# A change to a kernel

A Trainium2 kernel in raw Bass. Each change is traced through the code before it is run; then its result is given, and at the end why.

## The inputs

From the reference program:

~~~python
D_MODEL = 1024
BATCH = 1
SEQ = 256
DEPTH = 2
HEAD_DIM = 64
MIX_WIDTH = D_MODEL
N_HEADS_A = (MIX_WIDTH // 2) // (2 * HEAD_DIM)
DV_A = 2 * HEAD_DIM
N_HEADS_B = (MIX_WIDTH // 2) // HEAD_DIM
DILATED_PATTERNS = ((128, 1), (512, 4), (2048, 16))
N_HEADS_C = (MIX_WIDTH // 2) // HEAD_DIM
MOBA_BLOCK = 256
MOBA_TOPK = 3
MOBA_Q_CHUNK = 16
N_HEADS_D = (MIX_WIDTH // 2) // HEAD_DIM
FORGET_BIAS_INIT = 4.0
Q_BLOCK = 128
NUM_BUCKETS = 32
MAX_DISTANCE = 128
N_BIAS_HEADS = max(N_HEADS_A + N_HEADS_B, N_HEADS_C)
D_FF = -(-8 * D_MODEL // (3 * 256)) * 256
LN_EPS = 1e-5
DEEPNORM_ALPHA = (2 * DEPTH) ** 0.25
DEEPNORM_BETA = (8 * DEPTH) ** -0.25
ATTN_SCALE = HEAD_DIM ** -0.5
AB_SIZES = [N_HEADS_A * 2 * HEAD_DIM, N_HEADS_A * 2 * HEAD_DIM, N_HEADS_A * DV_A,
            N_HEADS_B * HEAD_DIM, N_HEADS_B * HEAD_DIM, N_HEADS_B * HEAD_DIM]
CD_SIZES = [N_HEADS_C * HEAD_DIM] * 3 + [N_HEADS_D * HEAD_DIM] * 3 + [N_HEADS_D]
IN_AB = sum(AB_SIZES)
def setup_inputs(seed=0):
    out = dict(first_inputs(seed))
    for name, value in second_inputs(seed + 1).items():
        if name != "x":
            out[name + "_2"] = value
    return out
def setup_inputs(seed=0):
    import zlib
    import numpy as np
    out = dict(_drawn_inputs(seed))
    spreads = {}
    factors = {'b_ada': 2.987,
     'diff_subln_g': 8.0,
     'forget_b': 24.696,
     'ssd_conv_b_2': 3.359,
     's5_a_re_2': 64.0,
     's5_b_re_2': 2.892,
     's5_b_im_2': 2.887,
     's5_c_re_2': 2.883,
     's5_c_im_2': 2.886,
     's5_b_glu_2': 8.0,
     'attn_q_norm_2': 8.0,
     'attn_k_norm_2': 8.0,
     'attn_rel_bias_2': 8.0,
     'pool_scale_2': 3.12}
    for name, (base, spread) in spreads.items():
        noise = np.random.default_rng([zlib.crc32(name.encode()), seed]).standard_normal(out[name].shape)
        drawn = base * np.exp(spread * noise) if base else spread * noise
        out[name] = jnp.asarray(drawn.astype(out[name].dtype))
    for name, factor in factors.items():
        out[name] = (out[name] * factor).astype(out[name].dtype)
    return out
~~~

## The kernel

This version passes the check below. Parts that the changes do not touch are left out, as marked.

~~~python
from contextlib import ExitStack
import numpy as np
import concourse.bass as bass
from concourse import mybir
F32 = mybir.dt.float32
F32R = mybir.dt.float32r
BF16 = mybir.dt.bfloat16
ACT = mybir.ActivationFunctionType
ALU = mybir.AluOpType
AX = mybir.AxisListType
P = 128
T = 256
TT = T // P
D = 1024
KC = D // P
# ... lines 16 to 19 left out
RING = 3
# ... lines 21 to 26 left out
LAMBDA_INIT = 0.2
# ... lines 28 to 61 left out
    add = np.stack([causal] * 4 + [dilated] * 8 + [causal] * 8).astype(np.float32)
# ... lines 63 to 68 left out
def build_program(nc, a, out):
    ctx = ExitStack()
    with ctx:
# ... lines 72 to 75 left out
        bank = [ctx.enter_context(nc.psum_tensor(f"bank{i}", [P, 512], F32)) for i in range(8)]
# ... lines 77 to 79 left out
        x = sb("x", [P, TT, D])
        t32 = sb("t32", [P, KC, T])
        hH = sb("hH", [P, KC, T], F32R)
        hL = sb("hL", [P, KC, T], F32R)
        mix = sb("mix", [P, 10368])
# ... lines 85 to 88 left out
        ones = sb("ones", [P, P])
# ... lines 90 to 92 left out
        adaC = sb("adaC", [P, 2, 32])
# ... lines 94 to 96 left out
        silc = sb("silc", [P, KC])
        wsmall = sb("wsmall", [P, 2, KC, 8])
# ... lines 99 to 105 left out
        nat = t32[:].rearrange("p k t -> p (k t)").rearrange("p (a n) -> p a n", a=TT)
# ... lines 107 to 114 left out
        qT = carve(mix, 0, KC, T)
        kT = carve(mix, 2048, KC, T)
        v = carve(mix, 4096, TT, D)
# ... lines 118 to 122 left out
        act = carve(mix, 512, 512)
        gsc = carve(mix, 1024, 512)
# ... lines 125 to 136 stand in the diff
        proj_evac = sem("proj_evac")
        ada_step = [sem(f"ada_step{i}") for i in range(2)]
        ada_mm = [sem(f"ada_mm{i}") for i in range(2)]
        ada_out = [sem(f"ada_out{i}") for i in range(2)]
# ... lines 141 to 153 left out
        def ev(name):
            if name not in events:
                events[name] = sem("e_" + name)
            return events[name]
# ... lines 158 to 181 left out
        HEADS = {
            "ab": [(h, 64 * m, 128 * h, 128, h, 128 * h) for h in range(4) for m in range(2)]
# ... lines 184 to 188 left out
        HEAD0 = {"ab": 0, "cd": 16, "odd": 32}
        FLIPS = {"ab": 6, "cd": 4, "odd": 4}
        FLIP_BANK = {"ab": 0, "cd": 0, "odd": 4}
# ... lines 192 to 196 left out
        FLIP0 = {"ab": 0, "cd": 6, "odd": 10}
# ... lines 198 to 200 left out
        ones_col = ones[:, 0:1]
# ... lines 202 to 208 left out
        lam = carve(small, 64, 8)
# ... lines 210 to 213 left out
        neg_lam = small[:, 138:139]
# ... lines 215 to 379 left out
        def even_act(act_e, A, step, transposed, upper_part):
            for k in range(4):
                act_e.wait_ge(ev("conv_done"), k + 1)
                xs = xbcT[:, 2 * k:2 * k + 2, :]
                A(xs, xs, ACT.Silu).then_inc(ev("xbc_silu"), 1)
            A(zn, zn, ACT.Silu).then_inc(ev("z_silu"), 1)
# ... lines 386 to 424 left out
        def even_dve(dve, step, split_py, transposed, lower_part):
            TTn, TS, STT = dve.tensor_tensor, dve.tensor_scalar, dve.scalar_tensor_tensor
# ... lines 427 to 429 left out
            def dt_logs():
# ... lines 431 to 433 left out
                STT(sp8[0], sp8[1], -1.0, sp8[1], ALU.mult, ALU.min).then_inc(ev("dt_abs"), 1)
# ... lines 435 to 481 left out
            for s in range(9):
                if s < 8:
# ... lines 484 to 490 left out
                    STT(w[:, 2 * P:3 * P], upper[:], c1, bc[:, P:T], ALU.subtract, ALU.add).then_inc(ev("arg_done"), 1)
# ... lines 492 to 511 left out
            dve.sem_inc(ev("ssd_done"), 1)
            dve.wait_ge(ev("mag_in"), 1)
            step(dve.memset(magT[:, :, 0:1], 0.0))
            for h in range(2):
# ... lines 516 to 518 left out
                mag = magT.rearrange("p n c -> p (n c)")[:, 512 * h:512 * h + 512]
# ... lines 520 to 526 left out
                dve.tensor_tensor_scan(z[:, 0, :], mag, z[:, 0, :], 0.0, ALU.mult, ALU.add).then_inc(ev("s5_lo"), 1)
                step(dve.tensor_tensor_scan(z[:, 1, :], mag, z[:, 1, :], 0.0, ALU.mult, ALU.add))
                TTn(w[:, 0, :], z[:, 1, :], c5, ALU.mult)
                STT(w[:, 1, :], z[:, 1, :], -1.0, s5, ALU.mult, ALU.mult).then_inc(ev("s5_mine"), 1)
# ... lines 531 to 577 left out
        def odd_dve(dve, step, split_py, transposed, lower_part, attention):
            TTn, TS = dve.tensor_tensor, dve.tensor_scalar
# ... lines 580 to 583 left out
            def head_norm(i, z):
                dve.wait_ge(ev("qk_std"), i + 1)
                step(dve.reciprocal(hstat[:, i, :], hstd[:, i, :]))
# ... lines 587 to 605 left out
            for b in range(2):
                last = TS(kT[:, 2 * b:2 * b + 2, :], bank[2 + b][:].rearrange("p (c t) -> p c t", c=2),
# ... lines 608 to 612 left out
            dve.sem_inc(nat_ready, 2)
# ... lines 614 to 618 left out
        def pooling(pool, step):
# ... lines 620 to 626 left out
            for g, (w, z) in enumerate(zip(POOL_WINDOWS, pooled)):
                step(pool.tensor_scalar(z[:, 16:T], z[:, 16:T], 1.0 / w, None, ALU.mult))
                step(pool.tensor_tensor(z[:, 0:16], z[:, 0:16], poolc[:, 16 * g:16 * g + 16], ALU.mult))
                pool.tensor_tensor(z, z, uTo[:, g, :], ALU.subtract).then_inc(ev("pooled"), 1)
        block = ctx.enter_context(nc.Block())
        @block.sync
        def _(sp):
            def unit(slot, n, src):
                sp.wait_ge(lo_ready, n + (LO0 - RING + 1))
                sp.dma_start(raw[:, slot, :].rearrange("p (k c) -> p k c", k=src.shape[1]), src)\
                    .then_inc(raw_full[slot], 16)
            def qkv(name, w):
                n0 = START[name]
                with sp.Fori(0, 2) as m:
                    with sp.Fori(0, 2) as j:
# ... lines 642 to 649 left out
            def ffn(name):
# ... lines 651 to 659 left out
                with sp.Fori(1, FC - 1) as i:
                    body(i)
                tail = (col_unit(wg, g0 + FF - UC), col_unit(wu, u0 + FF - UC), row_unit(wd, FF - 2 * UC), row_unit(wd, FF - UC))
# ... lines 663 to 680 stand in the diff
            qkv("cd", a["w_in_cd"][0])
            straight("o_cd", [row_unit(o_w["o_cd"], UC * u) for u in range(4)])
# ... lines 683 to 691 left out
            sp.wait_ge(ev("x_final"), 2)
            sp.dma_start(out[0].rearrange("(a p) d -> p a d", p=P), x[:]).then_inc(out_done, 16)
            sp.wait_ge(out_done, 16)
        @block.gpsimd
        def _(pool):
# ... lines 697 to 699 left out
            def ada(l, slot, c0, used):
                pool.wait_ge(ada_step[slot], used)
                pool.dma_start(ada_b[0:1, slot, :], a["b_ada"][l:l + 1, bass.ds(c0, 512)]).then_inc(ada_full[slot], 16)
                pool.dma_start(ada_raw[:, slot, :].rearrange("p (k c) -> p k c", k=KC),
                               a["w_ada"][l][:, bass.ds(c0, 512)].rearrange("(k p) c -> p k c", p=P))\
                    .then_inc(ada_full[slot], 16)
# ... lines 706 to 720 left out
            load(wsmall[:, 1], a["even_w_in_2"][0][:, 1536:1544].rearrange("(k p) c -> p k c", p=P), ev("narrow_in"))
            pool.wait_ge(ev("toep_rows"), 2)
# ... lines 723 to 729 stand in the diff
            ada(0, 1, 3072, 16)
            ada(0, 0, 2560, 24)
            for c in range(1, 4):
                ada(0, 1, 3072 + 512 * c, 16 + 8 * c)
            def load_ln(l, n):
                pool.dma_start(lnv[:, 0, :], a["ln_g"][l, n:n + 1, :].to_broadcast([P, D])).then_inc(ln_loaded, 16)
                pool.dma_start(lnv[:, 1, :], a["ln_b"][l, n:n + 1, :].to_broadcast([P, D])).then_inc(ln_loaded, 16)
            for l in range(2):
                pool.wait_ge(nat_ready, 2 * TR[("o_ab", "o_cd")[l]] + 2)
                load_ln(l, 0)
                if l == 0:
                    pool.dma_start(bias[:, 0:8, :], toep_tile(12, 8)).then_inc(toep_in, 16)
                    ada(0, 0, 5120, 32)
                    with pool.Fori(0, 2) as m:
                        with pool.Fori(0, 4) as j:
                            ada(1, 1, m * 3072 + j * 512, (m * 4 + j) * 8 + 48)
                    ada(0, 0, 5632, 40)
                pool.wait_ge(ln_used, 2 * l + 1)
                load_ln(l, 1)
                if l == 0:
                    with pool.Fori(0, 2) as m:
                        with pool.Fori(0, 2) as j:
                            ada(1, 0, m * 3072 + j * 512 + 2048, (m * 2 + j) * 8 + 48)
# ... lines 753 to 763 left out
            def complex_mul(dst, u, w, tmp):
                step(pool.tensor_tensor(tmp[0], u[0], w[0], ALU.mult))
                step(pool.tensor_tensor(tmp[1], u[1], w[1], ALU.mult))
                step(pool.tensor_tensor(dst[0], tmp[0], tmp[1], ALU.subtract))
# ... lines 768 to 774 left out
            co, si, mag = s5c[:, 0, :], s5c[:, 1, :], s5c[:, 4, :]
            step(pool.tensor_tensor(power(1)[0], mag, co, ALU.mult))
            step(pool.tensor_tensor(power(1)[1], mag, si, ALU.mult))
# ... lines 778 to 780 left out
            step(pool.tensor_tensor(tmp16[0], mag, mag, ALU.mult))
# ... lines 782 to 785 left out
            complex_mul(at(2), (co, si), (co, si), tmp16)
# ... lines 787 to 800 left out
            for j in range(CHUNK):
                k = CHUNK - 1 - j
                pr, pi = (z.unsqueeze(2).to_broadcast([P, 16, 16]) for z in power(k)) if k else (None, None)
                for ri, (one, two, op) in enumerate(((bb[:, 0], bb[:, 1], ALU.subtract), (bb[:, 1], bb[:, 0], ALU.add))):
# ... lines 805 to 853 left out
        def _(act_e):
# ... lines 855 to 862 left out
            def split_py(n):
                split(n % RING, n, n // RING + 1)
            def ada_evac(slot, cnt, gdst=None, cdst=None, b=None):
                act_e.wait_ge(ada_mm[slot], cnt + 2)
                if gdst is not None:
                    A(gdst, bank[b or 7][:], ACT.Copy, bias=1.0).then_inc(ada_out[slot], 1)
                else:
                    A(cdst, bank[b or (0, 3)[slot]][:, 0:4], ACT.Copy).then_inc(ada_out[slot], 1)
            def upper_part(name, g):
# ... lines 872 to 875 left out
                A(hH[:, 2 * g:2 * g + 2, :], t32[:, 2 * g:2 * g + 2, :], ACT.Copy).then_inc(th_ready, 1)
            def transposed(name, scale=None, offset=0.0, groups=4, direct=False):
                for g in range(groups):
                    if not direct:
                        if g % 2 == 0:
                            act_e.wait_ge(tr_done, TRD[name] + g + 2)
                            for c in (2 * g + 2, 2 * g + 3):
                                last = A(t32[:, c, :], bank[TURN_BANK[name] + 1 + g][:, (c % 2) * T:(c % 2) * T + T], ACT.Identity,
                                         scale=scale(c), bias=offset(c) if offset else 0.0)
                            last.then_inc(t32_odd, 1)
                        upper_part(name, g)
                        continue
                    act_e.wait_ge(tr_done, TRD[name] + g + 1)
                    for c in (2 * g, 2 * g + 1):
                        last = A(hH[:, c, :], bank[4 + g][:, (c % 2) * T:(c % 2) * T + T], ACT.Copy,
                                 scale=scale(c) if scale else 1.0)
                    last.then_inc(th_ready, 1)
            def mixer(name, o, l):
# ... lines 894 to 926 left out
                def ada_done(slot, cnt, b):
                    if slot == 0:
                        half, m = (cnt - 2) % 2, (cnt - 2) // 2 % 2
# ... lines 930 to 1019 left out
            def ffn(name, with_ada=False):
# ... lines 1021 to 1024 left out
                def silu(i):
                    act_e.wait_ge(act_mul, i + f) if not (isinstance(i, int) and i + f == 0) else None
                    if name in RFFN:
                        act_e.wait_ge(g_scaled, i + (11 * RFFN[name] + 1))
                        A(sil, gsc, ACT.Silu).then_inc(sil_done, 1)
                    else:
                        A(sil, bank[4][:], ACT.Silu).then_inc(sil_done, 1)
# ... lines 1032 to 1051 left out
                if with_ada:
                    with act_e.Fori(0, 2) as m:
                        with act_e.Fori(0, 4) as j:
                            b = m * 4 + j
                            body(b + 1)
                            ada_evac(1, b + 6, cdst=adaC[:, 1, bass.ds(b * 4, 4)], b=7)
                if with_ada:
                    body(9)
                    ada_evac(0, 4, gdst=gate1[:, 1, 0:512], b=6)
# ... lines 1061 to 1066 left out
                if with_ada:
                    ada_evac(0, 5, gdst=gate1[:, 1, 512:1024], b=6)
# ... lines 1069 to 1087 left out
            def rms_turned(name, scale, direct, early=None):
                square(name, 0)
                split_py(START[name] + 1 if early is None else early)
# ... lines 1091 to 1094 left out
                act_e.wait_ge(row_mm, RMS[name] + 1)
                A(rowR[:], bank[ROW_BANK[name]][:, ROW_AT[name]:ROW_AT[name] + T], ACT.Copy).then_inc(row_ready, 1)
            def load(dst, src):
# ... lines 1098 to 1103 stand in the diff
                n = int(np.prod(src.shape)) // P
                load(rows[at:at + n, :], src.rearrange("a (k p) -> (a k) p", p=P))
            load(rows[C_S5D:C_S5D + 4, :], a["s5_d_2"][0].rearrange("(m g) i -> m (g i)", m=4))
# ... lines 1107 to 1109 left out
            load(rowC[0:16, :], a["s5_a_re_2"][0].rearrange("(n g) p -> n (g p)", g=2))
            load(rowC[16:32, :], a["s5_a_im_2"][0].rearrange("(n g) p -> n (g p)", g=2))
# ... lines 1112 to 1138 stand in the diff
                if l == 1:
                    transposed(p, joined(0, 1), joined(8, 1))
# ... lines 1141 to 1196 left out
        def _(dve):
            step = Chain(dve, v_step)
            TTn, TS, STT = dve.tensor_tensor, dve.tensor_scalar, dve.scalar_tensor_tensor
            def split(slot, n):
# ... lines 1201 to 1203 left out
                TTn(wL[:, slot, :], raw[:, slot, :], wH[:, slot, :].bitcast(F32), ALU.subtract).then_inc(lo_ready, 1)
            def split_py(n):
                split(n % RING, n)
# ... lines 1207 to 1221 stand in the diff
                    dve.wait_ge(ada_full[slot], cnt * 32 - 32)
                    dve.wait_ge(ada_mm[slot], cnt + 1)
                acc = ada_acc[:, slot, :]
                for k in range(lo, hi):
                    if k:
                        dve.wait_ge(ada_step[slot], cnt * 8 + k)
                    STT(acc, ada_raw[:, slot, 512 * k:512 * k + 512], silc[:, k:k + 1], ada_b[:, slot, :] if k == 0 else acc,
                        ALU.mult, ALU.add).then_inc(ada_step[slot], 1)
            def lower_part(r, g):
                dve.wait_ge(th_ready, 4 * r + g + 1)
                TTn(hL[:, 2 * g:2 * g + 2, :], t32[:, 2 * g:2 * g + 2, :], hH[:, 2 * g:2 * g + 2, :].bitcast(F32),
                    ALU.subtract).then_inc(tl_ready, 1)
            def transposed(name, scale=None, offset=None, whole=True, groups=4, direct=False):
                r, base = TR[name], TRD[name]
                if direct:
                    for g in range(groups):
                        dve.wait_ge(th_ready, 4 * r + g + 1)
                        for c in (2 * g, 2 * g + 1):
                            src, upper_c = bank[4 + g][:, (c % 2) * T:(c % 2) * T + T], hH[:, c, :].bitcast(F32)
                            if scale:
                                last = STT(hL[:, c, :], src, scale(c), upper_c, ALU.mult, ALU.subtract)
                            else:
                                last = TTn(hL[:, c, :], src, upper_c, ALU.subtract)
                        last.then_inc(tl_ready, 1)
                    return
                if whole:
                    dve.wait_ge(tr_done, base + groups)
                for g in range(groups):
                    if g % 2 and groups == 4:
                        lower_part(r, g - 1)
                        continue
                    dve.wait_ge(tr_done, base + g + 1)
                    for c in (2 * g, 2 * g + 1):
                        src, dst = bank[TURN_BANK[name] + g][:, (c % 2) * T:(c % 2) * T + T], t32[:, c, :]
                        sc = scale(c) if scale else None
                        if offset:
                            last = TS(dst, src, sc, offset(c), ALU.mult, ALU.add)
                        elif sc is not None:
                            last = TS(dst, src, sc, None, ALU.mult)
                        else:
                            last = dve.tensor_copy(dst, src)
                    last.then_inc(t32_ready, 1)
                    if g:
                        lower_part(r, g - 1)
                lower_part(r, groups - 1)
            def mixer(name, o, l):
                n0, g0, heads = START[name], HEAD0[name], HEADS[name]
                def maxima(i):
                    g, b = g0 + i, heads[i][4]
                    dve.wait_ge(s_ready, g + 1)
                    if b is None:
# ... lines 1273 to 1282 left out
                def normalise(i):
# ... lines 1284 to 1286 left out
                    step(dve.reciprocal(rs[:, g % 4, :], sums[:, g % 4, :]))
                    second = l == 0 and i < 8 and i % 2 == 1
                    if second:
                        step(TS(rs[:, g % 4, :], rs[:, g % 4, :], neg_lam, None, ALU.mult))
                        dve.wait_ge(o_done, g)
                    for tt in range(TT):
                        src, dst = bank[3][:, tt * dv:tt * dv + dv], nat[:, tt, oc:oc + dv]
                        r = rs[:, g % 4, tt:tt + 1]
                        if second:
                            last = STT(dst, src, r, dst, ALU.mult, ALU.add)
                        else:
                            last = TS(dst, src, r, None, ALU.mult)
# ... lines 1299 to 1311 left out
                else:
                    dve.wait_ge(ev("fd_mm"), 1)
                    step(TS(F8[1], bank[7][0:8, 0:T], a8[:, 0:1], -1.0, ALU.add, ALU.mult))
                    STT(F8[0], F8[1], -1.0, F8[1], ALU.mult, ALU.min).then_inc(ev("fd_abs"), 1)
# ... lines 1316 to 1326 left out
                    TTn(F8L[:, 128:384], F8[3], F8H[:, 128:384].bitcast(F32), ALU.subtract).then_inc(ev("forget_lo"), 1)
                dve.wait_ge(flip_out, FLIP0[name] + FLIPS[name])
                for it in range(1, 5):
                    for i in range(4):
# ... lines 1331 to 1360 left out
                        else:
                            if i == 0:
                                split_py(n0 + 14)
                            elif i == 2:
                                split_py(n0 + 15)
                                if l == 0:
                                    dve.wait_ge(ada_out[1], 7)
# ... lines 1368 to 1375 left out
                dve.sem_inc(nat_ready, 2)
                dve.wait_ge(ada_out[0], (5, 11)[l])
# ... lines 1378 to 1406 left out
            def ffn(name, with_ada=False):
                n0, f = START[name], 11 * FFN[name]
                by_row = rowR[:].unsqueeze(1).to_broadcast([P, 2, T])
                halves = lambda z: z.rearrange("p (a t) -> p a t", a=2)
                def scaled(i, n):
                    if name in RFFN:
                        dve.wait_ge(unit_used, n + (USED0 + 1))
                        TTn(halves(gsc), halves(bank[4][:]), by_row, ALU.mult).then_inc(g_scaled, 1)
                def product(i, n):
                    dve.wait_ge(unit_used, n + (USED0 + 1))
                    up = bank[5][:]
                    if name in RFFN:
                        TTn(halves(usc), halves(bank[5][:]), by_row, ALU.mult).then_inc(u_scaled, 1)
# ... lines 1420 to 1424 left out
                def hidden(i, n):
                    product(i, n)
                    TTn(aL[:], halves(act), aH[:].bitcast(F32), ALU.subtract).then_inc(act_lo, 1)
# ... lines 1428 to 1446 left out
                if with_ada:
                    ada(0, 4)
                    body(9)
                    ada(0, 5)
# ... lines 1451 to 1456 left out
                TTn(hL[:, 0:2, :], halves(act), hH[:, 0:2, :].bitcast(F32), ALU.subtract).then_inc(act_lo, 1)
# ... lines 1458 to 1463 left out
            def layer_norm(e, gate, y):
                def gated(tt, h):
                    y_in(tt, h, y)
                    at = slice(512 * h, 512 * h + 512)
                    return TTn(nat[:, tt, at], bank[SUM_BANK[y] + 2 * tt + h][:], gate1[:, gate, at], ALU.mult)
# ... lines 1469 to 1472 left out
                def normalise(tt):
                    dve.wait_ge(std_ready, 2 * e + tt + 1)
                    step(dve.reciprocal(rstd[:, tt:tt + 1], std[:, tt:tt + 1]))
                    TS(x[:, tt, :], x[:, tt, :], mv[:, tt, 0:1], rstd[:, tt:tt + 1], ALU.subtract, ALU.mult).then_inc(nat_ready, 1)
                gated(0, 0)
                step(gated(0, 1))
                step(STT(x[:, 0, :], x[:, 0, :], ALPHA, nat[:, 0, :], ALU.mult, ALU.add))
# ... lines 1480 to 1482 left out
                for h in range(2):
                    at = slice(512 * h, 512 * h + 512)
                    step(gated(1, h))
                    step(STT(x[:, 1, at], x[:, 1, at], ALPHA, nat[:, 1, at], ALU.mult, ALU.add))
# ... lines 1487 to 1492 left out
            def affine(e):
# ... lines 1494 to 1501 left out
                dve.sem_inc(ln_used, 1)
            def residual(add, y, last=False):
                for tt in range(TT):
                    for h in range(2):
                        y_in(tt, h, y)
                        xs = x[:, tt, 512 * h:512 * h + 512]
                        ins = STT(xs, bank[2 * tt + h][:], add, xs, ALU.mult, ALU.add)
# ... lines 1509 to 1511 left out
            def row_scale(name):
                for tt in range(TT):
                    dve.wait_ge(ssq_ready, 2 * RMS[name] + tt + 1)
                    step(dve.reciprocal(rstd[:, tt:tt + 1], std[:, tt:tt + 1]))
                    TS(diag[:, tt, :], ident[:], rstd[:, tt:tt + 1], None, ALU.mult).then_inc(diag_ready, 1)
            def rms_turned(name, scale, direct):
                transposed(name, scale, direct=direct, whole=False)
                split_py(START[name] + 1)
                row_scale(name)
                split_py(START[name] + 2)
# ... lines 1522 to 1539 stand in the diff
            step(dve.memset(toepE[:, 383:384], 0.0))
            dve.tensor_copy(toepE[:, 128:383], relrow[:, 255:0:-1]).then_inc(ev("toep_rows"), 1)
            dve.tensor_tensor_reduce(out=lamrow[:, 0:64], in0=lamrow[:, 0:64], in1=lamrow[:, 64:128], scale=1.0,
# ... lines 1543 to 1559 stand in the diff
            step(TTn(th, dt, ai, ALU.mult))
            step(TS(t10, th, 1.0 / (2.0 * np.pi), ROUND_MAGIC, ALU.mult, ALU.add))
            step(TS(t10, t10, ROUND_MAGIC, None, ALU.subtract))
            step(STT(r, t10, -TWO_PI_PARTS[0], th, ALU.mult, ALU.add))
# ... lines 1564 to 1597 stand in the diff
                step(TTn(lnS[:, e, 0:8], lnC[:, 8 * e:8 * e + 8], sc, ALU.mult))
                step(TTn(lnS[:, e, 8:16], lnC[:, 32 + 8 * e:40 + 8 * e], sc, ALU.mult))
                step(TTn(lnS[:, e, 8:16], lnS[:, e, 8:16], sh, ALU.add))
# ... lines 1601 to 1603 left out
            def normed(e):
                name = LN_TR[e]
                transposed(name, lambda c: lnS[:, e, c:c + 1], lambda c: lnS[:, e, 8 + c:9 + c], whole=False)
# ... lines 1607 to 1611 left out
            for l, (p, o, f) in enumerate((("ab", "o_ab", "ff0"), ("cd", "o_cd", "ff1"))):
                if l == 1:
                    normed(1)
# ... lines 1615 to 1620 stand in the diff
                    dve.wait_ge(ada_out[1], 15)
                    join(1, 1, 0)
# ... lines 1623 to 1649 left out
        def _(pe):
            mm = pe.matmul
            def unit_in(slot, n):
                pe.wait_ge(lo_ready, n + (LO0 + 1))
                return (wH[:, slot, :].rearrange("p (k c) -> p k c", k=KC), wL[:, slot, :].rearrange("p (k c) -> p k c", k=KC))
            def cols_unit(slot, n, dst, name=None):
                H, L = unit_in(slot, n)
                for ft in range(2):
                    for k in range(KC):
# ... lines 1659 to 1661 left out
                        for i, (w, h) in enumerate(((wh, hH), (wh, hL), (wl, hH))):
                            last = mm(dst[:, ft * T:ft * T + T], w, h[:, k, :], start=(k == 0 and i == 0),
                                      stop=(k == KC - 1 and i == 2))
                last.then_inc(unit_used, 1)
            def toks_unit(slot, n, dst, name=None):
                H, L = unit_in(slot, n)
                for tt in range(TT):
                    for k in range(KC):
# ... lines 1670 to 1672 left out
                        for i, (h, w) in enumerate(((hh, H), (hh, L), (hl, H))):
                            last = mm(dst[:, tt * UC:tt * UC + UC], h, w[:, k, :], start=(k == 0 and i == 0),
                                      stop=(k == KC - 1 and i == 2))
                last.then_inc(unit_used, 1)
            def part(slot, n, dst, tokens, lo, hi, name=None):
                if lo == 0:
                    pe.wait_ge(lo_ready, n + (LO0 + 1))
                H, L = (w[:, slot, :].rearrange("p (k c) -> p k c", k=KC) for w in (wH, wL))
                for g in range(lo, hi):
                    half, k = g // KC, g % KC
                    at, out_c = slice(half * P, half * P + P), slice(half * T, half * T + T)
                    if name and half == 0 and k % 2 == 0:
# ... lines 1685 to 1689 left out
                    for i, (w, z) in enumerate(pairs):
                        last = mm(dst[:, out_c], w, z, start=(k == 0 and i == 0), stop=(k == KC - 1 and i == 2))
                if hi == 2 * KC:
# ... lines 1693 to 1709 left out
            def rows_last(n, first, second, ready=None):
# ... lines 1711 to 1717 left out
                rows_half(a_slot, *first, 1, False, False).then_inc(unit_used, 1)
                rows_half(b_slot, *second, 1, False, True).then_inc(unit_used, 1)
            def ada(l, slot, cnt, gate, b=None):
                pe.wait_ge(ada_step[slot], cnt * 8 + 8)
                pe.wait_ge(ada_out[slot], cnt + 1)
                acc = ada_acc[:, slot, :]
                if gate:
                    mm(bank[b or 7][:], ones[:], acc, start=True, stop=True).then_inc(ada_mm[slot], 1)
                else:
                    b = bank[b or (0 if slot == 0 else 3)]
                    for u in range(4):
                        last = mm(b[:, u:u + 1], acc[:, u * P:u * P + P], ones_col, start=True, stop=True)
                    last.then_inc(ada_mm[slot], 1)
            def transposed(name, src, chunks=KC):
                for tt in range(TT):
                    if tt and name in XPART:
                        pe.wait_ge(x_part, XPART[name] + 1)
                    else:
                        pe.wait_ge(nat_ready, 2 * TR[name] + tt + 1)
                    for k in range(chunks):
                        at = (k % 2) * T + tt * P
                        dst, piece = bank[TURN_BANK[name] + k // 2][:, at:at + P], src[:, tt, k * P:k * P + P]
                        if tt and k == 4 and name in XPART:
                            pe.wait_ge(nat_ready, 2 * TR[name] + 2)
                        last = pe.transpose(dst, piece, ident[:])
                        if tt and k % 2:
                            last.then_inc(tr_done, 1)
# ... lines 1745 to 1757 left out
            def mixer(name, o, l):
                n0, u0, g0, heads = START[name], PROJ[name], HEAD0[name], HEADS[name]
                def dense(it, lo, hi):
                    for u in range(3):
                        first, end = max(lo - 16 * u, 0), min(hi - 16 * u, 16)
# ... lines 1763 to 1774 left out
                def scores(i):
# ... lines 1776 to 1787 left out
                    mm(sc[:, 128:384], q[:, P:T], k, start=(b is not None), stop=True, skip_group_check=True).then_inc(s_ready, 1)
# ... lines 1789 to 1843 left out
                for it in range(1, 5):
                    for i in range(4):
# ... lines 1846 to 1853 left out
                        if it < 4:
                            dense(it, 12 * i, 12 * i + 12)
                            if l == 0 and (it, i) == (1, 0):
                                pe.wait_ge(ada_out[0], 4)
# ... lines 1858 to 1864 left out
                        else:
                            if i == 0:
                                pe.wait_ge(proj_evac, u0 + 12 + EVAC0)
                            if i == 1:
                                pe.wait_ge(ada_out[1 - l], (7, 10)[l])
# ... lines 1870 to 1932 left out
            def ffn(name, with_ada=False):
# ... lines 1934 to 1953 left out
                if with_ada:
                    body(9)
                    ada(0, 0, 4, True, 6)
# ... lines 1957 to 1963 left out
                if with_ada:
                    ada(0, 0, 5, True, 6)
                rows_last(n0 + 31, (aH, aL, 0), (hH, hL, 0), ready=FC + f)
            def ada_late(b):
                pe.wait_ge(ada_step[1], b * 8 + 56)
                pe.wait_ge(ada_out[1], b + 7)
                for u in range(4):
                    last = mm(bank[7][:, u:u + 1], ada_acc[:, 1, u * P:u * P + P], ones_col, start=True, stop=True)
                last.then_inc(ada_mm[1], 1)
            pe.wait_ge(ev("first_in"), 32)
# ... lines 1974 to 1980 stand in the diff
            pe.wait_ge(ev("dt_rows"), 1)
# ... lines 1982 to 1992 stand in the diff
                if l == 1:
                    transposed(p, x)
# ... lines 1995 to 2025 left out
_SHAPE = (1, T, D)
# ... lines 2027 to 2039 left out
~~~

## The check

Each version is built for the chip and then run in the instruction-level simulator with its race detector on. The run must end, and the outputs must be finite and agree with the reference within bounds. A version can fail by a data race, a semaphore race, a deadlock, NaN or inf, wrong values, a read of memory that it has not written, or a refusal by the build. The simulator fills memory that was never written with NaN and refuses most reads of bytes that still belong to an earlier tile.

## Change 1, to the kernel above

~~~diff
--- before.py
+++ after.py
@@ -125,12 +125,14 @@
         usc = carve(mix, 1536, 512)
         ada_raw = carve(late, 0, 2, KC * 512)
         ada_acc = carve(late, 8192, 2, 512)
-        first_raw = [z.rearrange("p (k c) -> p k c", k=KC) for z in
-                     (ada_raw[:, 0, :], ada_raw[:, 1, :], mix[:, 0:KC * 512], ada_raw[:, 0, :])]
+        first_raw = [[z.rearrange("p (k c) -> p k c", c=512) for z in halves] for halves in
+                     ((ada_raw[:, 0, 0:2048], ada_raw[:, 0, 2048:4096]), (ada_raw[:, 1, 0:2048], ada_raw[:, 1, 2048:4096]),
+                      (mix[:, 0:2048], mix[:, 2048:4096]), (t32[:].rearrange("p k t -> p (k t)"), mix[:, 4096:6144]))]
         lnv = carve(mix, 1024, 2, D)
         PT = carve(late, 4096, 2, 384)
         gate1 = sb("gate1", [P, 2, D])
         ada_b = carve(late, 9216, 2, 512)
+        first_b = gate1[:].rearrange("p a (b c) -> p (a b) c", c=512)
         raw_full = [sem(f"raw_full{i}") for i in range(RING)]
         ada_full = [sem(f"ada_full{i}") for i in range(2)]
         hi_ready, lo_ready, unit_used = sem("hi_ready"), sem("lo_ready"), sem("unit_used")
@@ -663,18 +665,19 @@
                 for u, src in enumerate(tail):
                     n = n0 + 29 + u
                     unit(n % RING, n, src)
-            def first_ada(b, reused):
-                if reused:
-                    sp.wait_ge(ada_step[b % 2], 8)
-                sp.dma_start(ada_b[0:1, b % 2, :], a["b_ada"][0:1, 512 * b:512 * b + 512]).then_inc(ev(f"ada_in{b}"), 16)
-                sp.dma_start(first_raw[b], a["w_ada"][0][:, 512 * b:512 * b + 512].rearrange("(k p) c -> p k c", p=P))\
-                    .then_inc(ev(f"ada_in{b}"), 16)
-            sp.wait_ge(ev("ada_b_zero"), 1)
-            first_ada(0, False)
-            first_ada(1, False)
+            def first_ada(b):
+                for half in range(2):
+                    at = KC // 2 * half
+                    src = a["w_ada"][0][P * at:P * at + D // 2, 512 * b:512 * b + 512]
+                    sp.dma_start(first_raw[b][half], src.rearrange("(k p) c -> p k c", p=P))\
+                        .then_inc(ev(f"ada_in{b}{half}"), 16)
+            first_ada(0)
+            sp.wait_ge(ev("first_b_zero"), 1)
+            sp.dma_start(first_b[0:1].rearrange("p a c -> p (a c)"), a["b_ada"][0:1, 0:2048]).then_inc(ev("first_b"), 16)
+            first_ada(1)
             sp.dma_start(x[:], a["x"][0].rearrange("(a p) d -> p a d", p=P)).then_inc(ev("x_in"), 16)
-            first_ada(2, True)
-            first_ada(3, True)
+            first_ada(2)
+            first_ada(3)
             qkv("ab", a["w_in_ab"][0])
             straight("o_ab", [row_unit(o_w["o_ab"], UC * u) for u in range(4)])
             ffn("ff0")
@@ -723,7 +726,7 @@
             pool.dma_start(toep.ap()[0:20, :], toepA).then_inc(toep_out, 16)
             pool.dma_start(toep.ap()[20:28, :], toepE).then_inc(toep_out, 16)
             pool.wait_ge(toep_out, 32)
-            pool.wait_ge(ev("cols_ready"), 2)
+            pool.wait_ge(ev("cols_tr"), 1)
             pool.dma_start(bias[:, 0:12, :], toep_tile(0, 12)).then_inc(toep_in, 16)
             pool.wait_ge(ada_step[1], 16)
             ada(0, 0, 2048, 16)
@@ -1098,6 +1101,8 @@
                 act_e.dma_start(dst, src).then_inc(ev("rows_in"), 16)
             act_e.dma_start(ident[:], a["k_ident"]).then_inc(ev("first_in"), 16)
             act_e.dma_start(rows_c, a["c"].rearrange("o (k p) -> (o k) p", p=P)).then_inc(ev("first_in"), 16)
+            act_e.wait_ge(ev("c_cols"), 1)
+            A(silc[:], bank[0][:, 0:8], ACT.Silu).then_inc(ev("silc"), 1)
             for at, src in ((C_FF1, a["ffn1_norm_2"]), (C_MIX, a["mix_norm_2"]), (C_FF2, a["ffn2_norm_2"]),
                             (C_CONVB, a["ssd_conv_b_2"]), (C_CONVW, a["ssd_conv_w_2"][0]), (C_SSDN, a["ssd_norm_2"]),
                             (C_GLUB, a["s5_b_glu_2"]), (C_PSCALE, a["pool_scale_2"]), (C_SUBLN, a["diff_subln_g"])):
@@ -1112,27 +1117,26 @@
             load(rowL[0:32, :], a["ln_g"].rearrange("l n (k p) -> (l n k) p", p=P))
             load(rowL[32:64, :], a["ln_b"].rearrange("l n (k p) -> (l n k) p", p=P))
             load(dt2, a["s5_log_dt_2"][0].rearrange("(n g) -> n g", g=2))
-            act_e.wait_ge(ev("c_cols"), 1)
-            A(silc[:], bank[0][:, 0:8], ACT.Silu).then_inc(ev("silc"), 1)
             def first_ada(b):
                 ada_evac(b % 2, b // 2, cdst=adaC[:, 0, 4 * b:4 * b + 4])
             first_ada(0)
             first_ada(1)
             act_e.wait_ge(ev("lam_sums"), 1)
             A(lam[0:1, 2:4], lam[0:1, 0:2], ACT.Exp).then_inc(ev("lam_exp"), 1)
+            first_ada(2)
+            split_py(0)
+            first_ada(3)
+            act_e.wait_ge(ev("scale_ready"), 1)
+            transposed("ab", lambda c: adaC[:, 0, 8 + c:9 + c], lambda c: adaC[:, 0, c:c + 1])
+            split_py(1)
+            split_py(2)
             act_e.wait_ge(ev("cols_ready"), 2)
             step(A(s5c[:, 6, :], colC[:, 32:48], ACT.Exp))
             A(small[0:8, 175:176], a8[:, 2:3], ACT.Exp).then_inc(ev("s5_dt"), 1)
             act_e.wait_ge(ev("s5_angle"), 1)
             step(A(s5c[:, 4, :], s5c[:, 7, :], ACT.Exp))
-            first_ada(2)
             A(s5c[:, 9, :], s5c[:, 8, :], ACT.Sin, scale=0.5).then_inc(ev("s5_sin"), 1)
             A(s5c[:, 1, :], s5c[:, 8, :], ACT.Sin).then_inc(ev("s5_sin"), 1)
-            first_ada(3)
-            act_e.wait_ge(ev("scale_ready"), 1)
-            transposed("ab", lambda c: adaC[:, 0, 8 + c:9 + c], lambda c: adaC[:, 0, c:c + 1])
-            for n in range(RING):
-                split_py(n)
             e = 0
             for l, (p, o, f) in enumerate((("ab", "o_ab", "ff0"), ("cd", "o_cd", "ff1"))):
                 joined = lambda at, e: (lambda c: lnS[:, e, at + c:at + c + 1])
@@ -1207,15 +1211,16 @@
             def ada(slot, cnt, first=None):
                 if first is None:
                     dve.wait_ge(ada_full[slot], cnt * 32 - 32)
-                else:
-                    dve.wait_ge(ev(f"ada_in{first}"), 32)
                 dve.wait_ge(ada_mm[slot], cnt + 1)
                 acc = ada_acc[:, slot, :]
+                rows_b = ada_b[:, slot, :] if first is None else first_b[:, first, :]
                 for k in range(KC):
-                    src = ada_raw[:, slot, 512 * k:512 * k + 512] if first is None else first_raw[first][:, k, :]
+                    if first is not None and k % (KC // 2) == 0:
+                        dve.wait_ge(ev(f"ada_in{first}{2 * k // KC}"), 16)
+                    src = ada_raw[:, slot, 512 * k:512 * k + 512] if first is None else first_raw[first][2 * k // KC][:, k % (KC // 2), :]
                     if k:
                         dve.wait_ge(ada_step[slot], cnt * 8 + k)
-                    STT(acc, src, silc[:, k:k + 1], ada_b[:, slot, :] if k == 0 else acc, ALU.mult, ALU.add)\
+                    STT(acc, src, silc[:, k:k + 1], rows_b if k == 0 else acc, ALU.mult, ALU.add)\
                         .then_inc(ada_step[slot], 1)
             def ada_some(slot, cnt, lo, hi):
                 if lo == 0:
@@ -1522,18 +1527,20 @@
             for s, k in ((lo_ready, LO0), (unit_used, USED0), (proj_evac, EVAC0), (nat_ready, 2), (ada_mm[0], 1),
                          (ada_mm[1], 1), (ada_out[0], 1), (ada_out[1], 1)):
                 dve.sem_inc(s, k)
-            dve.memset(ada_b[:], 0.0).then_inc(ev("ada_b_zero"), 1)
             dve.memset(ones[:], 1.0)
+            dve.memset(first_b[:], 0.0).then_inc(ev("first_b_zero"), 1)
+            dve.memset(ada_b[:], 0.0)
             dve.memset(eps_ln, LN_EPS)
             dve.memset(eps_rms, RMS_EPS)
             dve.memset(zeros[:], 0.0).then_inc(ev("consts"), 1)
             dve.wait_ge(ev("silc"), 1)
+            dve.wait_ge(ev("first_b"), 16)
             ada(0, 0, 0)
-            ada(1, 0, 1)
             dve.wait_ge(setup_in, 16 * SETUP_LOADS)
             dve.wait_ge(ev("rows_in"), 16 * ROW_LOADS)
             dve.tensor_copy(rowC[32:48, :].rearrange("n (g p) -> n g p", g=2), dt2.unsqueeze(2).to_broadcast([16, 2, HD]))\
                 .then_inc(ev("dt_rows"), 1)
+            ada(1, 0, 1)
             dve.wait_ge(ev("toep_mm"), 1)
             TTn(toepA, bank[1][0:20, 0:TOEP], addc, ALU.add).then_inc(ev("toep_rows"), 1)
             dve.tensor_copy(toepE[:, 0:128], relrow[:, 256:257].to_broadcast([8, 128]))
@@ -1543,17 +1550,27 @@
                                      scalar=0.0, op0=ALU.mult, op1=ALU.add, accum_out=lam[0:1, 0:1])
             dve.tensor_tensor_reduce(out=lamrow[:, 128:192], in0=lamrow[:, 128:192], in1=lamrow[:, 192:256], scale=1.0,
                                      scalar=0.0, op0=ALU.mult, op1=ALU.add, accum_out=lam[0:1, 1:2]).then_inc(ev("lam_sums"), 1)
+            ada(0, 1, 2)
+            dve.wait_ge(ev("lam_exp"), 1)
+            step(TTn(lam[0:1, 4:5], lam[0:1, 3:4], lam[0:1, 2:3], ALU.subtract))
+            TS(lam[0:1, 5:6], lam[0:1, 4:5], -LAMBDA_INIT, None, ALU.add).then_inc(ev("lam_row"), 1)
+            ada(1, 1, 3)
             dve.wait_ge(ev("cols_tr"), 1)
             dve.tensor_copy(lnC[:], bank[2][:, 176:240])
             dve.tensor_copy(colC[:], bank[2][:, 128:176]).then_inc(ev("cols_ready"), 1)
             step(dve.tensor_copy(cols[:], bank[2][:, 0:NCOL]))
             TS(cols[:, C_SUBLN:C_SUBLN + 1], cols[:, C_SUBLN:C_SUBLN + 1], 1.0 - LAMBDA_INIT, None, ALU.mult)
             TS(cols[:, C_QN:C_QN + 1], cols[:, C_QN:C_QN + 1], ATTN_SCALE, None, ALU.mult).then_inc(ev("cols_ready"), 1)
-            dve.wait_ge(ev("lam_exp"), 1)
-            step(TTn(lam[0:1, 4:5], lam[0:1, 3:4], lam[0:1, 2:3], ALU.subtract))
-            TS(lam[0:1, 5:6], lam[0:1, 4:5], -LAMBDA_INIT, None, ALU.add).then_inc(ev("lam_row"), 1)
+            split_py(0)
+            dve.wait_ge(ada_out[0], 3)
+            dve.wait_ge(ada_out[1], 3)
+            step(TS(adaC[:, 0, 8:16], adaC[:, 0, 8:16], 1.0, None, ALU.add))
+            dve.sem_inc(ev("scale_ready"), 1)
+            transposed("ab", lambda c: adaC[:, 0, 8 + c:9 + c], lambda c: adaC[:, 0, c:c + 1], whole=False)
             dve.wait_ge(ev("lam_col"), 1)
-            dve.tensor_copy(neg_lam, bank[2][:, 256:257])
+            dve.tensor_copy(neg_lam, bank[1][:, 384:385])
+            split_py(1)
+            split_py(2)
             ar, ai = colC[:, 0:16], colC[:, 16:32]
             co, si, fr, fi, mag, t5, dt, th, r, sh, t10, t11 = (s5c[:, n, :] for n in range(12))
             dve.wait_ge(ev("s5_dt"), 1)
@@ -1564,34 +1581,27 @@
             step(STT(r, t10, -TWO_PI_PARTS[1], r, ALU.mult, ALU.add))
             step(STT(r, t10, -TWO_PI_PARTS[2], r, ALU.mult, ALU.add))
             step(TS(r, r, 3.1415925, -3.1415925, ALU.min, ALU.max))
-            TTn(th, dt, ar, ALU.mult).then_inc(ev("s5_angle"), 1)
-            ada(0, 1, 2)
-            ada(1, 1, 3)
-            dve.wait_ge(ada_out[0], 3)
-            dve.wait_ge(ada_out[1], 3)
-            step(TS(adaC[:, 0, 8:16], adaC[:, 0, 8:16], 1.0, None, ALU.add))
-            dve.sem_inc(ev("scale_ready"), 1)
-            transposed("ab", lambda c: adaC[:, 0, 8 + c:9 + c], lambda c: adaC[:, 0, c:c + 1], whole=False)
-            for n in range(RING):
-                split_py(n)
-            dve.wait_ge(ev("s5_sin"), 2)
-            step(TTn(t10, sh, sh, ALU.mult))
-            step(TS(co, t10, -2.0, 1.0, ALU.mult, ALU.add))
-            step(TTn(t10, mag, co, ALU.mult))
-            step(TS(t10, t10, -1.0, None, ALU.add))
-            step(TTn(t11, mag, si, ALU.mult))
-            step(TTn(th, ar, ar, ALU.mult))
-            step(TTn(r, ai, ai, ALU.mult))
-            step(TTn(th, th, r, ALU.add))
-            step(dve.reciprocal(t5, th))
-            step(TTn(th, t10, ar, ALU.mult))
-            step(TTn(r, t11, ai, ALU.mult))
-            step(TTn(th, th, r, ALU.add))
-            step(TTn(fr, th, t5, ALU.mult))
-            step(TTn(th, t11, ar, ALU.mult))
-            step(TTn(r, t10, ai, ALU.mult))
-            step(TTn(th, th, r, ALU.subtract))
-            step(TTn(fi, th, t5, ALU.mult))
+            step(TTn(th, dt, ar, ALU.mult))
+            dve.sem_inc(ev("s5_angle"), 1)
+            def s5_factors():
+                dve.wait_ge(ev("s5_sin"), 2)
+                step(TTn(t10, sh, sh, ALU.mult))
+                step(TS(co, t10, -2.0, 1.0, ALU.mult, ALU.add))
+                step(TTn(t10, mag, co, ALU.mult))
+                step(TS(t10, t10, -1.0, None, ALU.add))
+                step(TTn(t11, mag, si, ALU.mult))
+                step(TTn(th, ar, ar, ALU.mult))
+                step(TTn(r, ai, ai, ALU.mult))
+                step(TTn(th, th, r, ALU.add))
+                step(dve.reciprocal(t5, th))
+                step(TTn(th, t10, ar, ALU.mult))
+                step(TTn(r, t11, ai, ALU.mult))
+                step(TTn(th, th, r, ALU.add))
+                step(TTn(fr, th, t5, ALU.mult))
+                step(TTn(th, t11, ar, ALU.mult))
+                step(TTn(r, t10, ai, ALU.mult))
+                step(TTn(th, th, r, ALU.subtract))
+                step(TTn(fi, th, t5, ALU.mult))
             def join(e, l, at):
                 sh, sc = adaC[:, l, at:at + 8], adaC[:, l, at + 8:at + 16]
                 step(TS(sc, sc, 1.0, None, ALU.add))
@@ -1615,6 +1625,8 @@
                 mixer(p, o, l)
                 layer_norm(e, 0, o)
                 normed(e)
+                if l == 0:
+                    s5_factors()
                 ffn(f, with_ada=(l == 0))
                 if l == 0:
                     dve.wait_ge(ada_out[0], 7)
@@ -1974,7 +1986,6 @@
             pe.transpose(bank[0][:, 0:8], rows_c, ident[0:8, 0:8]).then_inc(ev("c_cols"), 1)
             pe.wait_ge(ev("consts"), 1)
             ada(0, 0, 0, False)
-            ada(0, 1, 0, False)
             pe.wait_ge(setup_in, 16 * SETUP_LOADS)
             pe.wait_ge(ev("rows_in"), 16 * ROW_LOADS)
             mm(bank[1][0:20, 0:TOEP], table, onehot, start=True, stop=True).then_inc(ev("toep_mm"), 1)
@@ -1982,11 +1993,12 @@
             pe.transpose(bank[2][:, 0:NCOL], rows, ident[0:NCOL, 0:NCOL])
             pe.transpose(bank[2][:, 176:240], rowL, ident[0:64, 0:64])
             pe.transpose(bank[2][:, 128:176], rowC, ident[0:48, 0:48]).then_inc(ev("cols_tr"), 1)
-            pe.wait_ge(ev("lam_row"), 1)
-            mm(bank[2][:, 256:257], ones[0:1, :], lam[0:1, 5:6], start=True, stop=True).then_inc(ev("lam_col"), 1)
-            ada(0, 0, 1, False)
+            ada(0, 1, 0, False)
             pe.wait_ge(ev("x_in"), 16)
             transposed("ab", x)
+            ada(0, 0, 1, False)
+            pe.wait_ge(ev("lam_row"), 1)
+            mm(bank[1][:, 384:385], ones[0:1, :], lam[0:1, 5:6], start=True, stop=True).then_inc(ev("lam_col"), 1)
             ada(0, 1, 1, False)
             pe.wait_ge(ada_out[0], 3)
             for l, (p, o, f) in enumerate((("ab", "o_ab", "ff0"), ("cd", "o_cd", "ff1"))):
~~~

### Trace

1. The hunks, in order.
- Setup: `first_raw` becomes four pairs of [P,4,512] views. Blocks 0 and 1 use halves of `ada_raw`, block 2 uses `mix[:, 0:4096]`, block 3 uses `t32` and `mix[:, 4096:6144]`. `first_b` is `gate1` seen as [P,4,512].
- SP: each block takes two DMAs, on `ada_in{b}{half}`. The four bias rows come in one DMA after `first_b_zero`. The `ada_step` waits go.
- Pool: the wait before the bias-tile DMA goes from `cols_ready` 2 to `cols_tr` 1.
- ACT: `silc` moves ahead of the row loads. `transposed("ab")` and the splits move ahead of the S5 activations.
- DVE: `ada` waits per half. Memsets are reordered. Blocks 2 and 3, the splits and the turn come earlier, and the S5 tail becomes `s5_factors()`, called after layer 0's `normed`.
- PE: `ada(0, 1, 0)` follows `cols_tr`; `transposed("ab")` precedes `ada(0, 0, 1)`; the lambda column moves to `bank[1][:, 384:385]`.

2. Shapes and increments. For half 1, `at` = 4 and the rows are 512:1024, split as k=4, p=128, against a [128,4,512] destination. `2 * k // KC` is 0 for k=0..3 and 1 for k=4..7. At k=0 and k=4 DVE waits for 16 on `ada_in{first}0` and `ada_in{first}1`. Each of those semaphores has one DMA, so 16 means landed, as the Trainium skill says of the full count. `t32` holds 8·256 = 2048 elements, exactly four 512-column rows. `first_b[0:1]` flattens to [1,2048], matching `b_ada[0:1, 0:2048]`.

3. Is `first_b` fully written before it is read? DVE memsets all of it and increments `first_b_zero`. SP waits for 1 and then writes partition 0. DVE waits `first_b` 16 before `ada(0, 0, 0)`. That chain covers DVE's own memset too. Later writes of `gate1` by `ada_evac(... gdst=...)` wait on an `ada_mm` count that follows later `ada_step` increments, behind all four bias reads.

4. `ada_b` loses its event. Its next writer is Pool's `ada`, after `pool.wait_ge(ada_step[1], 16)` and the used count of 16. Those increments come from DVE instructions queued behind the memset, and VectorE's queue is strict FIFO per the Trainium skill. The order holds.

5. Can block 3's unguarded DMA into `t32` collide with the turn? DVE reads `t32` in `ada(1, 1, 3)`, k=0..3. DVE's writes in `transposed("ab")` follow `dve.wait_ge(ada_out[1], 3)`, which needs PE's second slot-1 matmul, which waits `ada_step[1]` 16. ACT's writes of chunks 2, 3, 6 and 7 wait `scale_ready`, behind the same wait. Both are closed. For `mix[:, 4096:6144]` the printed later tenant is `v`, filled after projection. Whether setup staging is carved there or in `t32` is in left-out lines; no printed line shows an overlap.

6. Deadlock walk.
- DVE: `ada(0,0,0)` needs `silc`, `first_b` and `ada_mm[0]` ≥ 1, the last set up front. ACT's `silc` needs only `c_cols`, which needs the two `first_in` loads issued before it.
- PE: `ada_step[0]` 8 and `ada_out[0]` 1 bring `ada_mm[0]` to 2. PE then does `toep_mm`, waits `dt_rows`, and makes the transposes.
- DVE gives `dt_rows`, then `ada(1,0,1)`, bringing `ada_step[1]` to 8. PE's `ada(0,1,0)` brings `ada_mm[1]` to 2.
- ACT evacuates both blocks, so both `ada_out` reach 2, and issues the lambda Exp after `lam_sums`. DVE's `ada(0,1,2)` brings `ada_step[0]` to 16 before waiting `lam_exp`.
- PE turns x, then `ada(0,0,1)` gives `ada_mm[0]` = 3. `lam_row` arrives from DVE, and `ada(0,1,1)` needs `ada_step[1]` 16 from DVE's `ada(1,1,3)`.
- ACT takes block 2, split 0, block 3. DVE does split 0 and gives `scale_ready`. The turn and splits 1 and 2 pair up on both engines.
- ACT then gives `s5_dt`, DVE `s5_angle`, ACT two `s5_sin`. Every wait has an earlier supplier.

7. PSUM, PE writes. Does the earlier turn meet `ada(0, 0, 1)` in bank 0? In the old order `ada(0, 1, 1)` into bank 3 already followed the turn, and the turn's four banks are consecutive; a set of four within eight that excludes bank 3 is 4 to 7. Bank 0 is clear, and its earlier reader is covered by `ada_out[0]` 2.

8. The lambda column. The earlier bank 1 reader, `TTn(toepA, bank[1][0:20, 0:TOEP], ...)`, precedes `lam_row` on DVE, and PE waits `lam_row`. The single start=True matmul writes 128 rows of one column, and `neg_lam` reads exactly that after `lam_col`. Could projection overwrite bank 1 before that copy? Split 0 now precedes the copy, so unit 0 can start first; unit 1 needs `lo_ready` from split 1, which follows the copy. Unit 0's destination bank is left out, so this remains an unresolved exposure rather than a finding.

9. Bank 2. DVE copies `lnC`, `colC` and `cols` later than before. PE's projection needs `lo_ready` from split 0, which DVE issues after those copies. PE's only printed bank 2 write in between, the lambda matmul, has left the bank.

10. Pool's weaker wait. `cols_tr` orders the bias-tile DMA after PE has read `rows`, `rowL` and `rowC`. `cols_ready` 2 also put it behind the `lamrow` reductions, which follow the second `toep_rows` increment. If `lamrow` lay inside `bias`, that would be a race, but its placement is left out. `relrow`'s printed reads and `addc`'s precede `toep_rows` 2; `toepA` and `toepE` are covered by `toep_out` 32.

11. S5 delay. `s5_angle` now follows a stepped `th`, and `r` was stepped earlier. `s5_factors` waits `s5_sin` 2. Pool's `power(1)` reads follow its loop, whose l=1 trip waits `ln_used` 3; that is layer 1's first affine, after `s5_factors` in layer 0. `ar` and `ai` must survive in `colC` through a mixer; its declaration is not printed.

12. Weighing: no fault is established on the printed lines. The riskiest new access is the DMA into `t32` without a wait, closed by `dve.wait_ge(ada_out[1], 3)` before `scale_ready`. Remaining doubt sits in hidden placements: `lamrow` against `bias`, unit 0's bank, `colC`'s lifetime, and staging in `t32` or `mix`. The forecast is a pass; a failure would most likely be a data race.

Verdict before the run: it passes the check (chance of passing: 69 in 100).

### Result

The version passed the check. It also gave the right result on a Trainium2 chip.

## Why change 1 passed

A near version failed with a data race:

~~~text
PsumBankConflict: PSUM bank conflict (core 0): DVE READ(bank2) and the earlier PE WRITE(bank2) both use PSUM bank 2, partitions 0-31, and nothing orders them: the earlier instruction is PE instruction #34 and engine DVE is only synchronized with PE instructions through #13.
Prior Instruction I-4619 :  PE Matmult wait:S[e_lam_row]>=1 out=[dt.float32@bank2_set+256:[[512, 128], [1, 1]]] in=[dt.float32@s_small_set+69:[[512, 1], [1, 1]], dt.float32@s_ones_set:[[128, 1], [1, 128]]] start_tensor_calc=True stop_tensor_calc=True tile_size=(32, 128) tile_position=(0, 0)  update:S[e_lam_col]++1
[cut]
~~~

From that version to this one:

~~~diff
--- before.py
+++ after.py
@@ -1568,8 +1568,8 @@
             dve.sem_inc(ev("scale_ready"), 1)
             transposed("ab", lambda c: adaC[:, 0, 8 + c:9 + c], lambda c: adaC[:, 0, c:c + 1], whole=False)
+            dve.wait_ge(ev("lam_col"), 1)
+            dve.tensor_copy(neg_lam, bank[1][:, 384:385])
             split_py(1)
             split_py(2)
-            dve.wait_ge(ev("lam_col"), 1)
-            dve.tensor_copy(neg_lam, bank[2][:, 256:257])
             ar, ai = colC[:, 0:16], colC[:, 16:32]
             co, si, fr, fi, mag, t5, dt, th, r, sh, t10, t11 = (s5c[:, n, :] for n in range(12))
@@ -1999,5 +1999,5 @@
             ada(0, 0, 1, False)
             pe.wait_ge(ev("lam_row"), 1)
-            mm(bank[2][:, 256:257], ones[0:1, :], lam[0:1, 5:6], start=True, stop=True).then_inc(ev("lam_col"), 1)
+            mm(bank[1][:, 384:385], ones[0:1, :], lam[0:1, 5:6], start=True, stop=True).then_inc(ev("lam_col"), 1)
             ada(0, 1, 1, False)
             pe.wait_ge(ada_out[0], 3)
~~~

The change puts DVE's `lam_row` increment ahead of its copies out of bank 2 (`lnC`, `colC`, `cols`). Before the change those copies came first, so `pe.wait_ge(ev("lam_row"), 1)` also kept PE's lambda matmul behind them. That protection is gone. The line that removes the reported conflict is `mm(bank[1][:, 384:385], ...)`: it takes the write out of bank 2, and the earlier printed reader of bank 1, `TTn(toepA, bank[1][0:20, 0:TOEP], ...)`, still precedes `lam_row` on DVE.

The near version kept the matmul at `bank[2][:, 256:257]`. The message prints that instruction, with its `e_lam_row` wait and `bank2_set+256`, as PE #34, unordered against a DVE read of bank 2. Counting the printed PE instructions, #13 is likely the last matmul of `ada(0, 1, 0, False)`, which DVE waits for through `ada_mm[1]` in `ada(1, 1, 3)`. The read is therefore likely one of the bank 2 copies just after it; the message does not name which.

Disjoint columns do not help. The Trainium skill's PSUM page guards by bank × quadrant, and the message names bank 2, partitions 0-31. The `neg_lam` copy also moved ahead of `split_py(1)`, so unit 1 cannot start before it; that move alone was not run.

The trace in hindsight. The forecast was right. Steps 8 and 9 decided it: bank 1's reader precedes `lam_row`, and the lambda matmul "has left the bank" that is now copied later. Step 9 does not say that `lam_row` now comes before those copies, which is what makes the bank change necessary. Step 7's 4 to 7 is an inference, since `TURN_BANK` is left out. Steps 5, 8, 10 and 11 leave open staging in `t32` and `mix`, unit 0's bank, `lamrow` against `bias`, and `colC`'s lifetime. The pass shows that none of these failed the check, and the chip run gave the right result; neither shows the hidden lines.

To carry over. When a signal is moved ahead of other reads on the same engine, list what its waiter writes: a PSUM write in the same bank and quadrant as a read now placed after the signal has lost its order, even at disjoint columns, unless something else orders it after that read.
